# A change to a kernel

A Trainium2 kernel in raw Bass. Each change is traced through the code before it is run; then its result is given, and at the end why.

## The inputs

From the reference program:

~~~python
D_MODEL = 1024
BATCH = 1
SEQ = 1024
DEPTH = 2
DEC_BATCH = 8
DEC_SEQ = 1
PAST_LEN = 8192
PAGE_SIZE = 128
N_EVEN = (DEPTH + 1) // 2
N_ODD = DEPTH // 2
S5_WIDTH = D_MODEL // 2
S5_GROUP = 16
S5_GROUPS = S5_WIDTH // S5_GROUP
S5_STATE = 64
MLA_HEADS = 16
MLA_NOPE = 64
MLA_ROPE = 32
MLA_V = 64
MLA_Q_LORA = 384
MLA_KV_LORA = 256
MLA_THETA = 10000.0
MLA_SCALE = 1.0 / math.sqrt(MLA_NOPE + MLA_ROPE)
SWA_HEADS = 16
SWA_KV_HEADS = 4
SWA_HD = 64
SWA_GQ = SWA_HEADS // SWA_KV_HEADS
WINDOW = 128
ROT_DIM = SWA_HD // 4
ROPE_THETA = 500000.0
SWA_SCALE = 1.0 / math.sqrt(SWA_HD)
D_FF = 2816
CONV_W = 3
EPS = 1e-6
NEG = -1e30
Q_BLOCK = 128
EVEN_IN = S5_WIDTH + MLA_Q_LORA + MLA_KV_LORA + MLA_ROPE
EVEN_MIX = S5_WIDTH + MLA_HEADS * MLA_V
ODD_IN = (SWA_HEADS + 2 * SWA_KV_HEADS) * SWA_HD
ODD_MIX = SWA_HEADS * SWA_HD
kernel_name = 'hybrid_s5_mla_swa_convffn_step'
~~~

The reference program's inputs, by name, type and shape:

~~~text
x_prompt: float32 [1, 1024, 1024]
x_sample: float32 [8, 1, 1024]
page_table: int32 [8, 64]
state_s5_re: float32 [1, 8, 32, 64]
state_s5_im: float32 [1, 8, 32, 64]
cache_mla_ckv: float32 [1, 640, 128, 256]
cache_mla_krope: float32 [1, 640, 128, 32]
cache_swa_k: float32 [1, 8, 128, 4, 64]
cache_swa_v: float32 [1, 8, 128, 4, 64]
state_ffn_conv: float32 [2, 8, 2, 2816]
norm_mix: float32 [2, 1024]
norm_ffn: float32 [2, 1024]
final_norm: float32 [1024]
e_w_in: float32 [1, 1024, 1184]
e_s5_lam_re: float32 [1, 32, 64]
e_s5_lam_im: float32 [1, 32, 64]
e_s5_log_dt: float32 [1, 32]
e_s5_b_re: float32 [1, 32, 64, 16]
e_s5_b_im: float32 [1, 32, 64, 16]
e_s5_c_re: float32 [1, 32, 16, 64]
e_s5_c_im: float32 [1, 32, 16, 64]
e_s5_d: float32 [1, 512]
e_s5_w_glu: float32 [1, 512, 512]
e_s5_b_glu: float32 [1, 512]
e_q_norm: float32 [1, 384]
e_w_uq: float32 [1, 384, 16, 96]
e_kv_norm: float32 [1, 256]
e_w_uk: float32 [1, 256, 16, 64]
e_w_uv: float32 [1, 256, 16, 64]
e_w_out: float32 [1, 1536, 1024]
o_w_in: float32 [1, 1024, 1536]
o_sinks: float32 [1, 16]
o_w_out: float32 [1, 1024, 1024]
f_w_gate: float32 [2, 1024, 2816]
f_w_up: float32 [2, 1024, 2816]
f_conv_w: float32 [2, 3, 2816]
f_conv_b: float32 [2, 2816]
f_w_down: float32 [2, 2816, 1024]
~~~

## The kernel

This version passes the check below. Parts that the changes do not touch are left out, as marked.

~~~python
import math
from contextlib import ExitStack
import numpy as np
import concourse.bass as bass
from concourse import mybir
F32 = mybir.dt.float32
F32R = mybir.dt.float32r
I32 = mybir.dt.int32
ALU = mybir.AluOpType
ACT = mybir.ActivationFunctionType
AX = mybir.AxisListType.X
P = 128
D = 1024
KD = D // P
T = 1024
NS = 8
NT = T + NS
TT = NT // 3
QB = T // P
DFF = 2816
# ... lines 21 to 26 left out
NTILE5 = G5 * S5 // P
# ... lines 28 to 38 left out
class Chain:
    def __init__(self, eng, sem, start):
        self.eng, self.sem, self.n, self.local = eng, sem, start, 0
# ... lines 42 to 47 left out
    def link(self, ins):
        self.mark(ins)
        self.settle()
    def enter(self, i, per):
        self.base, self.local = self.n, 0
# ... lines 53 to 56 left out
class Slabs:
# ... lines 58 to 75 left out
    def split(self, pool, s, n, kc):
# ... lines 77 to 83 left out
        nc.gpsimd.tensor_tensor(self.lo[:, s, 0:kc, :], raw, hi.bitcast(F32),
                                ALU.subtract).then_inc(self.split_done[s], 1)
    def products(self, pe, s, n, kc, x_hi, x_lo, before=()):
# ... lines 87 to 99 left out
def build(nc, A, O):
    with ExitStack() as outer:
# ... lines 102 to 109 left out
        osb, _ = scope(outer)
# ... lines 111 to 125 left out
        dve_chain, act_chain, pool_chain = sem("dve_chain"), sem("act_chain"), sem("pool_chain")
        chain_at = {"dve": 0, "act": 0, "pool": 0}
        V = nc.vector
# ... lines 129 to 133 left out
            def _(sp):
                sp.dma_start(ident[:, :], A["ident"]).then_inc(const_in, 16)
                sp.dma_start(swap16[:, :], A["swap16"]).then_inc(const_in, 16)
                sp.dma_start(gains[:, :], A["gains"]).then_inc(const_in, 16)
                sp.dma_start(gq[:, :], A["gq"]).then_inc(const_in, 16)
                sp.wait_ge(const_in, CONST_LOADS * 16)
            @block.vector
            def _(dve):
                nc.vector.memset(ones[:, :], 1.0)
                nc.vector.memset(eps[:, :], EPS)
                for s in range(2):
                    dve.sem_inc(slabs.split_done[s], 1)
                    dve.sem_inc(slabs.mm_done[s], 1)
                    dve.sem_inc(slabs.free[s], 1)
# ... lines 148 to 159 left out
        def norm_dve(dve, i, m, x, gain, acc, sq):
            if gain is not None:
                dve.wait_ge(norm_hi, 8 * i + m + 1)
                V.scalar_tensor_tensor(out=lo(m), in0=x, scalar=gain, in1=hi(m).bitcast(F32),
                                       op0=ALU.mult, op1=ALU.subtract).then_inc(norm_lo, 1)
            if m:
# ... lines 166 to 168 left out
                V.tensor_tensor(acc, acc, sq, ALU.add).then_inc(norm_added, 1)
# ... lines 170 to 179 left out
        def norm_inverse(dve, ch, i):
            for t in range(3):
                dve.wait_ge(norm_root, 3 * i + t + 1)
                part = rstd[:, t * TT:(t + 1) * TT]
# ... lines 184 to 194 left out
        NPOW, LC = 10, 4
        NC5 = T // LC
# ... lines 197 to 199 left out
        pc, psn, nps = (small("s5_" + n, [P, NPOW, NTILE5]) for n in ("pc", "ps", "nps"))
        pw = small("s5_pow", [P, 2, LC + 1, NTILE5])
        dtv, mag, mag4, zr, zi, den, am, v1, v2, lr, th, va = (vec[:, q, :] for q in range(12))
        par_in, dt_done, th_done, trig_done = sem("s5_par_in"), sem("s5_dt_done"), sem("s5_th_done"), sem("s5_trig_done")
# ... lines 204 to 206 left out
        with ExitStack() as ctx:
# ... lines 208 to 224 left out
            with nc.Block() as block:
# ... lines 226 to 242 left out
                def _(pool):
                    with pool.Fori(0, 5) as i:
                        for s in range(2):
                            slabs.split(pool, s, i + n0, KD)
                @block.tensor
                def _(pe):
                    def lat_sums(i, a, *ts):
                        pe.wait_ge(lat_added, (2, 3)[i])
                        for t in ts:
# ... lines 252 to 266 left out
                def _(act):
                    ch = Chain(act, act_chain, chain_at["act"])
                    act.wait_ge(par_in, 16)
                    nc.scalar.activation(dtv, par[:, 2, :], ACT.Exp).then_inc(dt_done, 1)
                    act.wait_ge(th_done, 1)
                    nc.scalar.activation(mag, v1, ACT.Exp).then_inc(dt_done, 1)
                    act.wait_ge(th_done, 2)
                    nc.scalar.activation(psn[:, :, :], nps[:, :, :], ACT.Sin)
                    ch.link(nc.scalar.activation(pc[:, :, :], nps[:, :, :], ACT.Abs))
                    nc.scalar.activation(pc[:, :, :], pc[:, :, :], ACT.Sin, scale=-1.0,
                                         bias=halfpi[:, 0:1]).then_inc(trig_done, 1)
                    chain_at["act"] = ch.n
# ... lines 279 to 293 left out
                def _(dve):
                    ch = Chain(dve, dve_chain, chain_at["dve"])
                    def tt(out, a, b, op):
                        ch.link(V.tensor_tensor(out, a, b, op))
                    def ts(out, a, s1, s2, op0, op1=None):
                        ch.link(V.tensor_scalar(out, a, s1, s2, op0, op1) if op1 is not None
                                else V.tensor_scalar(out, a, s1, s2, op0))
                    V.memset(halfpi[:, :], float(np.pi / 2))
                    dve.wait_ge(par_in, 16)
                    li = par[:, 1, :]
                    ts(lr, par[:, 0, :], -1e-4, None, ALU.min)
                    dve.wait_ge(dt_done, 1)
                    V.tensor_tensor(v1, lr, dtv, ALU.mult).then_inc(th_done, 1)
                    tt(th, li, dtv, ALU.mult)
                    for j in range(NPOW):
                        m = V.tensor_scalar(psn[:, j, :], th, float(2 ** j), None, ALU.mult)
                    ch.link(m)
                    xa, k, r = (t[:, :, :] for t in (psn, pc, nps))
                    ts(k, xa, float(1 / (2 * np.pi)), MAGIC, ALU.mult, ALU.add)
                    ts(k, k, MAGIC, None, ALU.subtract)
                    for src, cc in ((xa, C1), (r, C2), (r, C3)):
                        ch.link(V.scalar_tensor_tensor(out=r, in0=k, scalar=-cc, in1=src, op0=ALU.mult, op1=ALU.add))
# ... lines 316 to 323 left out
                    def double(j, n0, n1):
                        n = n1 - n0
                        pcb, psb = (v[:, 2 + j, :].unsqueeze(2).broadcast_to((P, NTILE5, n)) for v in (pc, psn))
                        w = [t[:, 0:NTILE5 * n].rearrange("p (a b) -> p a b", b=n) for t in tmp]
                        c0, s0 = tab[:, 0, :, n0:n1], tab[:, 1, :, n0:n1]
                        step = 1 << j
                        V.tensor_tensor(w[0], c0, pcb, ALU.mult)
                        V.tensor_tensor(w[1], s0, psb, ALU.mult)
                        V.tensor_tensor(w[2], c0, psb, ALU.mult)
                        tt(w[3], s0, pcb, ALU.mult)
                        V.tensor_tensor(tab[:, 0, :, step + n0:step + n1], w[0], w[1], ALU.subtract)
                        tt(tab[:, 1, :, step + n0:step + n1], w[2], w[3], ALU.add)
                    def added(i, a, s, n):
# ... lines 337 to 339 left out
                        V.tensor_tensor(a[:, :], a[:, :], s[:, :], ALU.add).then_inc(lat_added, 1)
                    def scale(i, r, c0, cols, g0):
                        for t in range(3):
                            dve.wait_ge(lat_root, 3 * i + t + 1)
                            ch.mark(V.reciprocal(r[:, thirds[t]], r[:, thirds[t]]))
                        ch.settle()
                        for c in range(cols):
                            m = V.scalar_tensor_tensor(out=z[:, c0 + c, :], in0=z[:, c0 + c, :], scalar=gq[:, g0 + c:g0 + c + 1],
                                                       in1=r[:, :], op0=ALU.mult, op1=ALU.mult)
# ... lines 349 to 354 stand in the diff
                        double(j, 0, 1 << j)
                    evacuate(1)
                    double(6, 0, 64)
                    evacuate(2)
                    double(7, 0, 64)
                    evacuate(3)
# ... lines 361 to 374 left out
                    tt(kr_t[:, :], kr, kr_rot[:, 0, :], ALU.mult)
                    tt(kr_s[:, :], kr_s[:, :], kr_rot[:, 1, :], ALU.mult)
                    V.tensor_tensor(kr, kr_t[:, :], kr_s[:, :], ALU.add).then_inc(kr_done, 1)
                    evacuate(8)
                    evacuate(9)
                    chain_at["dve"] = ch.n
        mid = ExitStack()
        outer.enter_context(mid)
        zsb, _ = scope(mid)
        mix5 = zsb("mix5", [P, 4, NT])
        with ExitStack() as ctx:
# ... lines 386 to 388 left out
            bpow = sb("s5_bpow", [P, LC, 2, NTILE5, 32])
            wst = sb("s5_wst", [P, LC - 1, 2, 4, P])
            ca = sb("s5_ca", [P, LC, 2, NTILE5, 32])
            hh = late("s5_hh", [P, 2, 2, 4, NC5 + 4])
            kt = late("s5_kt", [P, LC, 4, P])
            g = late("s5_g", [P, 2, 4, NC5])
            blk, dd = few("s5_blk", [P, P]), few("s5_dd", [P, 4, P])
            last, sp_out = few("s5_last", [P, 2, NTILE5]), few("s5_pout", [P, 2, NTILE5])
            bus, dskip, h0 = few("s5_bus", [P, 2, NTILE5, NS]), few("s5_d", [P, 4]), few("s5_h0", [P, 2, NTILE5, NS])
            cw, czw = late("s5_c", [P, NTILE5, 2, 32]), late("s5_cz", [P, 2, NTILE5, 32])
            x8, hs, nhi = sb("s5_x8", [P, 4, NTILE5, NS]), few("s5_hs", [P, 2, NTILE5, NS]), few("s5_nhi", [P, NTILE5, NS])
            u4 = mix5[:, :, 0:T].rearrange("p m (j c) -> p m j c", j=LC)
            tm = [slabs.raw.rearrange("p s k c -> p (s k c)"), g.rearrange("p r k c -> p (r k c)"),
                  hh[:, 0].rearrange("p r k c -> p (r k c)"), hh[:, 1].rearrange("p r k c -> p (r k c)")]
            bank = ps("s5_bank", [P, 8, 512])
            u_ready, bt_done, bt_ev, bus_done, bus_ev = (sem("s5_" + n) for n in ("u_ready", "bt_done", "bt_ev", "bus_done", "bus_ev"))
            bpow_done, wst_done, wst_ev = sem("s5_bpow_done"), sem("s5_wst_done"), sem("s5_wst_ev")
            cz_done, kt_done, kt_ev, ca_done = sem("s5_cz_done"), sem("s5_kt_done"), sem("s5_kt_ev"), sem("s5_ca_done")
            s_done, s_read, h_done = sem("s5_s_done"), sem("s5_s_read"), sem("s5_h_done")
# ... lines 408 to 410 left out
            with nc.Block() as block:
                @block.sync
                def _(sp):
                    for dst, src in ((bw[:, :, :, :], "s5_b"), (cw[:, :, :, :], "s5_c"),
                                     (dskip[:, :], "s5_d"), (h0[:, :, :, :], "s5_h0")):
                        sp.dma_start(dst, A[src]).then_inc(par_in, 16)
                    sp.wait_ge(hs_done, 1)
                    store(sp, O["s5_s"].rearrange("r p s n -> p r s n"), hs[:, :, :, :])
# ... lines 419 to 424 stand in the diff
                    pe.wait_ge(par_in, 16 * 5)
                    for r in range(2):
                        for m in range(4):
                            mm = nc.tensor.transpose(bank[:, 4 + r, m * P:(m + 1) * P], bw[:, m, r, :], ident[:, :])
                    mm.then_inc(bt_done, 1)
                    for r in range(2):
                        for m in range(4):
                            for k in range(4):
                                mm = MM(bank[:, k, (r * 4 + m) * NS:(r * 4 + m + 1) * NS], bw[rows4[k], m, r, :],
                                        z[rows4[k], m, T:NT], start=True, stop=True)
                    mm.then_inc(bus_done, 1)
                    for l in range(1, LC):
# ... lines 437 to 439 left out
                            pe.wait_ge(bt_ev, 2)
                        if l == 3:
                            pe.wait_ge(wst_ev, 2)
                        for r in range(2):
                            for m in range(4):
                                mm = nc.tensor.transpose(bank[:, b0 + r, m * P:(m + 1) * P],
# ... lines 446 to 465 stand in the diff
                        for r in range(2):
                            for j in range(LC):
                                for k in range(4):
                                    l = LC - 1 - j
                                    w = bw[rows4[k], q, r, :] if l == 0 else wst[rows4[k], l - 1, r, q, :]
                                    mm = MM(bank[:, k, r * NC5:(r + 1) * NC5], w, u4[rows4[k], q, j, :],
                                            start=j == 0, stop=j == LC - 1)
# ... lines 473 to 478 stand in the diff
                            for b in range(2):
                                j0 = max(2 * b, l)
                                if j0 < 2 * b + 2:
                                    MM(bank[:, b0 + b, (j0 - 2 * b) * NC5:512], kt[:, l, q, :],
                                       u4[:, q, j0 - l:2 * b + 2 - l, :].rearrange("p a b -> p (a b)"),
                                       start=l == 0, stop=False)
                    def carried(q):
                        b0 = 4 + 2 * (q % 2)
                        if q == 0:
                            pe.wait_ge(ca_done, 1)
                        pe.wait_ge(h_done, q + 1)
                        for j in range(LC):
                            for r in range(2):
                                for k in range(4):
                                    mm = MM(bank[rows4[k], b0 + j // 2, (j % 2) * NC5:(j % 2 + 1) * NC5],
                                            ca[:, j, r, 4 * q + k, :], hh[:, q % 2, r, k, 3:NC5 + 3],
# ... lines 495 to 506 stand in the diff
                        for k in range(4):
                            MM(bank[rows4[k], 0, m * NS:(m + 1) * NS], cw[:, 4 * m + k, 0, :], hs[:, 0, 4 * m + k, :],
                               start=False, stop=False)
                        for k in range(4):
                            mm = MM(bank[rows4[k], 0, m * NS:(m + 1) * NS], cw[:, 4 * m + k, 1, :], nhi[:, 4 * m + k, :],
                                    start=False, stop=True)
                    mm.then_inc(ys_done, 1)
                @block.scalar
                def _(act):
                    ch = Chain(act, act_chain, chain_at["act"])
                    act.wait_ge(bt_done, 1)
                    for r in range(2):
                        nc.scalar.copy(bpow[:, 0, r, :, :].rearrange("p a b -> p (a b)"), bank[:, 4 + r, :]).then_inc(bt_ev, 1)
                    for m in range(4):
                        nc.scalar.copy(u4[:, m, :, :], z[:, m, 0:T].rearrange("p (c j) -> p j c", j=LC)).then_inc(u_ready, 1)
                    for l in range(1, LC):
# ... lines 523 to 526 left out
                    for q in range(4):
                        b0 = 4 + 2 * (q % 2)
                        act.wait_ge(y_done, q + 1)
                        nc.scalar.activation(mix5[:, q, 0:T].rearrange("p (c j) -> p j c", j=LC),
# ... lines 531 to 535 left out
                    chain_at["act"] = ch.n
                @block.vector
                def _(dve):
                    ch = Chain(dve, dve_chain, chain_at["dve"])
                    def tt(out, a, b, op):
                        ch.link(V.tensor_tensor(out, a, b, op))
                    def ts(out, a, s1, s2, op0, op1=None):
                        ch.link(V.tensor_scalar(out, a, s1, s2, op0, op1) if op1 is not None
                                else V.tensor_scalar(out, a, s1, s2, op0))
                    def upto(n):
                        dve.wait_ge(dve_chain, n)
                    ch.link(V.memset(blk[:, :], 0.0))
                    for k in range(4):
                        V.memset(blk[rows4[k], 32 * k:32 * k + 32], 1.0)
                    dve.wait_ge(par_in, 16 * 5)
                    li = par[:, 1, :]
                    for m in range(4):
                        V.tensor_scalar(dd[:, m, :], ident[:, :], dskip[:, m:m + 1], None, ALU.mult)
                    dve.wait_ge(bus_done, 1)
                    for m in range(2):
# ... lines 556 to 579 stand in the diff
                    by32 = lambda ap, n: ap.unsqueeze(3).broadcast_to((P, n, NTILE5, 32))
                    dve.wait_ge(bt_ev, 2)
                    p13r, p13i = by32(pw[:, 0, 1:LC, :], 3), by32(pw[:, 1, 1:LC, :], 3)
                    b0r, b0i = over(bpow[:, 0, 0], 3), over(bpow[:, 0, 1], 3)
                    V.tensor_tensor(ws(0, 3), b0r, p13r, ALU.mult)
                    V.tensor_tensor(ws(1, 3), b0i, p13i, ALU.mult)
                    V.tensor_tensor(ws(2, 3), b0r, p13i, ALU.mult)
                    tt(ws(3, 3), b0i, p13r, ALU.mult)
# ... lines 588 to 603 stand in the diff
                    V.tensor_tensor(t3(1), cw[:, :, 1, :], zb[1], ALU.mult)
                    V.tensor_tensor(t3(2), cw[:, :, 0, :], zb[1], ALU.mult)
                    tt(t3(3), cw[:, :, 1, :], zb[0], ALU.mult)
                    V.tensor_tensor(czw[:, 0], t3(0), t3(1), ALU.subtract)
# ... lines 608 to 630 stand in the diff
                        w = [bpow[:, t].rearrange("p r s c -> p (r s c)").rearrange("p (a b) -> p a b", b=NC5) for t in range(4)]
                        sr, si = bank[:, 0:4, 0:NC5], bank[:, 0:4, NC5:2 * NC5]
                        dve.wait_ge(s_done, q + 1)
                        V.tensor_tensor(w[0], tc, sr, ALU.mult)
                        ch.mark(V.tensor_tensor(w[1], tsn, si, ALU.mult))
                        first = ch.n
                        V.tensor_tensor(w[2], tc, si, ALU.mult)
                        ch.mark(V.tensor_tensor(w[3], tsn, sr, ALU.mult))
                        second = ch.n
                        upto(first)
                        ch.mark(V.tensor_tensor(w[0], w[0], w[1], ALU.add))
# ... lines 642 to 644 left out
                        ch.mark(V.tensor_tensor(w[2], w[2], w[3], ALU.subtract))
                        fourth = ch.n
                        for part, ready in ((0, third), (1, fourth)):
                            upto(ready)
                            for k in range(4):
                                m = V.tensor_tensor_scan(g[:, part, k, :], mag4[:, 4 * q + k:4 * q + k + 1].broadcast_to((P, NC5)),
                                                         w[2 * part][:, k, :], 0.0, ALU.mult, ALU.add)
# ... lines 652 to 657 left out
                        ch.mark(V.tensor_tensor(w[3], tc, g[:, 1], ALU.mult))
                        upto(ch.n - 1)
                        if q >= 2:
                            dve.wait_ge(y_done, q - 1)
                        V.tensor_tensor(hh[:, q % 2, 0, :, 4:NC5 + 4], w[0], w[2], ALU.subtract)
                        upto(ch.n)
# ... lines 664 to 669 stand in the diff
                        V.tensor_tensor(x8[:, 1], bus[:, 1], b8(zo), ALU.mult)
                        V.tensor_tensor(x8[:, 2], h0[:, 0], b8(a0), ALU.mult)
                        tt(x8[:, 3], h0[:, 1], b8(a1), ALU.mult)
                        V.tensor_tensor(x8[:, 0], x8[:, 0], x8[:, 1], op)
                        tt(x8[:, 2], x8[:, 2], x8[:, 3], op)
                        tt(hs[:, r], x8[:, 0], x8[:, 2], ALU.add)
                    ts(nhi[:, :, :], hs[:, 1], -1.0, None, ALU.mult)
                    dve.sem_inc(hs_done, 1)
                    for r, (a0, a1, op) in enumerate(((zr, zi, ALU.subtract), (zi, zr, ALU.add))):
                        V.tensor_tensor(v1, last[:, 0, :], a0, ALU.mult)
                        tt(v2, last[:, 1, :], a1, ALU.mult)
                        tt(sp_out[:, r, :], v1, v2, op)
                    dve.sem_inc(fin_done, 1)
                    chain_at["dve"] = ch.n
# ... lines 684 to 690 left out
                def _(sp):
                    sp.dma_start(wg[:, :, :, :], A["s5_wglu"].rearrange("m p k c -> p m k c")).then_inc(w_in, 16)
                    sp.dma_start(bg[:, :], A["s5_bglu"]).then_inc(w_in, 16)
                @block.tensor
                def _(pe):
                    pe.wait_ge(w_in, 32)
                    for m in range(4):
                        if m >= 2:
                            pe.wait_ge(gate_done, m - 1)
                        for t in range(3):
                            for k in range(4):
                                last_mm = nc.tensor.matmul(out[:, m % 2, t, 0:TT], wg[:, m, k, :],
                                                           mix5[:, k, t * TT:(t + 1) * TT], start=k == 0, stop=k == 3)
                        last_mm.then_inc(mm_done, 1)
                @block.scalar
                def _(act):
                    act.wait_ge(w_in, 32)
                    for m in range(4):
                        act.wait_ge(mm_done, m + 1)
                        nc.scalar.activation(gate[:, m, :].rearrange("p (a b) -> p a b", a=3), out[:, m % 2, :, 0:TT],
                                             ACT.Sigmoid, bias=bg[:, m:m + 1]).then_inc(gate_done, 1)
                @block.vector
                def _(dve):
                    dve.wait_ge(mm_done, 4)
                    for m in range(4):
                        dve.wait_ge(gate_done, m + 1)
                        nc.vector.tensor_tensor(mix5[:, m, :], mix5[:, m, :], gate[:, m, :], ALU.mult)
# ... lines 718 to 728 left out
        with ExitStack() as ctx:
# ... lines 730 to 738 left out
            over = sb("mla_over", [P, 1, P])
# ... lines 740 to 747 left out
            def unit(u):
                qd, big, hh = u // 4, u % 2, u // 2 % 2
                qb = ((0, 7), (1, 6), (2, 5), (3, 4))[qd % 4][big]
                return qd, big, hh, qb, 2 * (qd // 4) + hh
            def batches(u):
                qd, big, hh, qb, _ = unit(u)
                b = 6 * qd + 3 * hh + big
                return [(b + j, 4 * j, min(4, qb + 1 - 4 * j)) for j in range(1 + big)]
            def score(u):
                _, big, hh, qb, _ = unit(u)
                s = bank[:, 2 * hh:2 * hh + 2, :].rearrange("p a b -> p (a b)") if big else bank[:, 4, :]
                return s[:, 0:(qb + 1) * P]
            last_of = lambda pr: 4 * (pr // 2) + 2 + pr % 2
            split3 = lambda ap: ap.rearrange("p (a b) -> p a b", a=3)
            split2 = lambda ap: ap.rearrange("p (a b) -> p a b", a=2)
            with nc.Block() as block:
                @block.sync
                def _(sp):
                    sp.dma_start(mask[:, :, :], A["masks"]).then_inc(mask_in, 16)
                    sp.dma_start(rot[:, :, :], A["rot_mla"]).then_inc(rot_in, 16)
                    with sp.Fori(0, 4) as gi:
                        sp.wait_ge(proj, gi * NPROJ + 1)
                        sp.dma_start(wq[:, :, :], A["w_uq"][bass.ds(gi, 1)].rearrange("a p k c -> p (a k) c")).then_inc(w_in, 16)
                        sp.dma_start(wkv[:, :, :], A["w_ukv"][bass.ds(gi, 1)].rearrange("a p k c -> p (a k) c")).then_inc(w_in, 16)
                    sp.wait_ge(dve_ev, 4 * 5)
                    sp.dma_start(wukT[:, :, :], A["w_ukT"]).then_inc(dec_w_in, 16)
                    sp.dma_start(wuv[:, :, :], A["w_uv"]).then_inc(dec_w_in, 16)
                    sp.dma_start(sel[:, :], A["sel"]).then_inc(dec_w_in, 16)
                @block.gpsimd
                def _(pool):
                    with pool.Fori(0, 4) as gi:
                        for pr in range(NPAIR):
                            big = pr % 2
                            pool.wait_ge(rinv_done, gi * NPAIR + (pr + 1))
                            nc.gpsimd.tensor_tensor(diag[:, big], ident[:, :].unsqueeze(1).broadcast_to((P, 2, P)),
                                                    rinv[:, 2 * big:2 * big + 2].unsqueeze(2).broadcast_to((P, 2, P)),
                                                    ALU.mult).then_inc(diag_done, 1)
                @block.tensor
                def _(pe):
                    pe.sem_inc(proj, 1)
                    MM = nc.tensor.matmul
                    with pe.Fori(0, 4) as gi:
# ... lines 790 to 821 left out
                        def scores(u):
                            qd, big, hh, qb, h = unit(u)
# ... lines 824 to 827 left out
                            for c0 in range(0, (qb + 1) * P, 512):
                                c1 = min((qb + 1) * P, c0 + 512)
                                m = MM(score(u)[:, c0:c1], qg[:, h, qb * P:(qb + 1) * P], kg[:, h, c0:c1], start=True, stop=True)
                            m.then_inc(s_done, 1)
                        def turn(u):
                            qd, big, hh, qb, h = unit(u)
# ... lines 834 to 841 left out
                        def values(pr):
# ... lines 843 to 845 left out
                            pe.wait_ge(o_done, gi * NPAIR + (pr + 1))
# ... lines 847 to 851 left out
                            pe.wait_ge(diag_done, gi * NPAIR + (pr + 1))
# ... lines 853 to 869 left out
                def _(act):
                    act.sem_inc(exp_done, 1)
                    act.sem_inc(t_ev, 1)
                    with act.Fori(0, 4) as gi:
# ... lines 874 to 886 left out
                        def exponential(u):
                            qd, big, hh, qb, _ = unit(u)
# ... lines 889 to 891 left out
                            nc.scalar.activation(prob[big][:, hh, 0:(qb + 1) * P], score(u), ACT.Exp, scale=MLA_SCALE,
                                                 bias=nmx[:, u % 4:u % 4 + 1],
                                                 accum_out=rs[:, qd % 2, 2 * big + hh:2 * big + hh + 1]).then_inc(exp_done, 1)
                        def turned(u):
                            qd, big, hh, qb, _ = unit(u)
# ... lines 897 to 908 left out
                def _(dve):
# ... lines 910 to 916 left out
                    with dve.Fori(0, 4) as gi:
# ... lines 918 to 937 left out
                        def maximum(u):
                            qd, big, hh, qb, _ = unit(u)
# ... lines 940 to 945 left out
                        def inverse(pr):
                            big = pr % 2
                            dve.wait_ge(exp_done, gi * UNITS + (last_of(pr) + 2))
                            V.reciprocal(rinv[:, 2 * big:2 * big + 2],
                                         rs[:, pr // 2 % 2, 2 * big:2 * big + 2]).then_inc(rinv_done, 1)
                        def outputs(pr):
                            qd, big, _, qb, _ = unit(last_of(pr))
                            dve.wait_ge(pv_done, gi * NPAIR + (pr + 1))
                            ch.link(V.tensor_copy(over[:, 0, :], bank[:, 7, big * 256 + P:big * 256 + 2 * P]))
                            V.tensor_tensor(mixa[:, bass.ds(gi * 2 + qd // 4, 1), qb * P:(qb + 1) * P],
                                            bank[:, 7:8, big * 256:big * 256 + P], over[:, :, :], ALU.mult).then_inc(o_done, 1)
# ... lines 957 to 976 left out
        with ExitStack() as ctx:
# ... lines 978 to 1012 left out
            with nc.Block() as block:
                @block.sync
                def _(sp):
                    sp.dma_start(page_row[:, :], A["pages"].rearrange("(o n) p -> o (n p)", o=1)).then_inc(pages_in, 16)
                    sp.wait_ge(pages_in, 16)
                    with sp.Fori(0, NS) as n:
                        for c in range(NCH):
                            sp.wait_ge(pv_done, n * NCH + (c + 1))
                            _, numbers = nc.values_load_multi_w_load_instructions(
                                page_row[0:1, bass.ds(n * PAGES + c * CP, CP)], engines=[mybir.EngineType.SP],
                                min_val=0, max_val=POOL_PAGES - 1,
                                skip_runtime_bounds_check_because="page numbers name pages of the pool")
                            for pg, page in enumerate(numbers):
                                sp.dma_start(ck[:, c % SLOTS, pg, :], A["cache"][bass.ds(page, 1)].rearrange("a s c -> s (a c)")
                                             ).then_inc(page_in[(c % SLOTS) * NQ + pg // 4], 16)
                @block.tensor
                def _(pe):
                    MM = nc.tensor.matmul
# ... lines 1031 to 1126 left out
                def _(pool):
                    one = ones[:, 0:ROPE].unsqueeze(1).broadcast_to((P, CP, ROPE))
                    with pool.Fori(0, NS) as n:
                        for c in range(NCH):
                            for quad in range(NQ):
                                pool.wait_ge(page_in[(c % SLOTS) * NQ + quad], n * 128 + (c // SLOTS + 1) * 64)
                            pool.wait_ge(s_done, n * NCH * NQ + (c * NQ + 1))
                            nc.gpsimd.tensor_tensor(kr[:, c % 2], ck[:, c % SLOTS, :, KVL:CW], one, ALU.mult).then_inc(kr_done, 1)
# ... lines 1135 to 1179 left out
                def _(dve):
# ... lines 1181 to 1216 left out
                    def outputs(n, c):
# ... lines 1218 to 1222 left out
                        V.scalar_tensor_tensor(out=one(o_all[:, bass.ds(n, 1), :]), in0=one(o_all[:, bass.ds(n, 1), :]),
                                               scalar=decay[:, k], in1=bank[:, 6, 0:KVL],
                                               op0=ALU.mult, op1=ALU.add).then_inc(o_ev, 1)
# ... lines 1226 to 1253 left out
                    V.tensor_tensor(wts[:, :], m_all[:, :], bank[:, 5, 0:NS], ALU.subtract).then_inc(act_i, 1)
# ... lines 1255 to 1280 left out
        def ffn_sp(sp, layer, n):
            sp.dma_start(taps[:, :, :], A["f_taps"][layer]).then_inc(ffn_small_in, 16)
            sp.dma_start(past[:, :, :, :], A["f_past"][layer]).then_inc(ffn_small_in, 16)
            c0 = 0
            for gs in GROUPS:
# ... lines 1286 to 1294 left out
                n, c0 = n + gs + KD // 2, c0 + gs
# ... lines 1296 to 1338 left out
        def ffn_dve(dve, ch, layer, n, x, last):
# ... lines 1340 to 1344 left out
            c0 = 0
            for grp, gs in enumerate(GROUPS):
# ... lines 1347 to 1380 left out
                if grp + 1 < len(GROUPS):
                    with dve.Fori(0, KD // 2) as mi:
                        for s in range(2):
                            dve.wait_ge(slabs.mm_done[s], mi + (n + 2))
                            xm = x[:, bass.ds(mi * 2 + s, 1), :].rearrange("p o (a b) -> p (o a) b", a=3)
                            V.tensor_tensor(xm, xm, slabs.out[:, s, :, 0:TT], ALU.add).then_inc(slabs.free[s], 1)
                else:
                    for m in range(KD):
                        dve.wait_ge(slabs.mm_done[m % 2], n + m // 2 + 2)
                        V.tensor_tensor(v3(x[:, m, :]), v3(x[:, m, :]), slabs.out[:, m % 2, :, 0:TT],
                                        ALU.add).then_inc(slabs.free[m % 2], 1)
                        last(m)
                n, c0 = n + KD // 2, c0 + gs
# ... lines 1394 to 1427 left out
        def out_rests(dve, src, p, p0):
            for k in range(4):
                dve.wait_ge(part_hi, p0 + 4 * p + k + 1)
                V.tensor_tensor((mA_lo, mB_lo)[p % 2][:, k, :], src(k), (mA_hi, mB_hi)[p % 2][:, k, :].bitcast(F32),
                                ALU.subtract).then_inc(part_lo, 1)
# ... lines 1433 to 1436 left out
        def out_add(dve, n, m):
            dve.wait_ge(slabs.mm_done[m % 2], n + m // 2 + 2)
            V.tensor_tensor(v3(x[:, m, :]), v3(x[:, m, :]), slabs.out[:, m % 2, :, 0:TT],
                            ALU.add).then_inc(slabs.free[m % 2], 1)
# ... lines 1441 to 1459 left out
                def _(sp):
                    out_sp(sp, "e_w_out", 3, n_out)
                    ffn_sp(sp, 0, n_ffn)
                    with sp.Fori(0, 2) as i:
                        for s in range(2):
                            slabs.load(sp, s, i + n_in, KD, A["o_w_in"][bass.ds(i * 2 + s + 8, 1)].rearrange("a p k m -> p (a k) m"))
                    sp.wait_ge(slabs.free[0], n_in - 2)
                    sp.dma_start(rots[:, :, :], A["rot_swa"]).then_inc(rots_in, 16)
                    ffn_store(sp, 0)
                    with sp.Fori(0, 4) as i:
                        for s in range(2):
                            slabs.load(sp, s, i + (n_in + 2), KD, A["o_w_in"][bass.ds(i * 2 + s, 1)].rearrange("a p k m -> p (a k) m"))
                @block.gpsimd
                def _(pool):
                    out_pool(pool, 3, n_out)
                    ffn_pool(pool, n_ffn)
                    with pool.Fori(0, 6) as i:
                        for s in range(2):
                            slabs.split(pool, s, i + n_in, KD)
# ... lines 1479 to 1501 left out
                def _(act):
                    out_parts(act, src0[0], 0, n_out)
                    for k in range(KD):
                        act.dma_start(x[:, k, :], A["x"][k]).then_inc(norm_x_in[k], 16)
                    out_parts(act, src0[1], 1, n_out)
                    out_parts(act, src0[2], 2, n_out)
                    out_norm_act(act, 1, n_out + 8, gain_of(2))
                    norm_roots(act, 1, tot, D)
                    ffn_act(act, 0, n_ffn)
                    out_norm_act(act, 2, n_in - 4, gain_of(1))
                    norm_roots(act, 2, tot, D)
                    for v in range(4):
                        act.wait_ge(vt_done, v + 1)
                        nc.scalar.copy(vn[:, 2 * v:2 * v + 2, :].rearrange("p a b -> p (a b)"), extra[:, v % 2, :]).then_inc(vt_ev, 1)
# ... lines 1516 to 1548 left out
        with ExitStack() as ctx:
# ... lines 1550 to 1564 left out
            mx, m4, nm, dsm, rs, es, den, rinv = (sb("swa_" + n, [P, 2, 4]) for n in
# ... lines 1566 to 1580 left out
            with nc.Block() as block:
# ... lines 1582 to 1603 left out
                def _(pe):
                    MM = nc.tensor.matmul
# ... lines 1606 to 1659 left out
                def _(act):
# ... lines 1661 to 1675 left out
                    def outputs(i, j):
                        s, p, half = units[j]
                        c0 = 4 * p + 2 * half
# ... lines 1679 to 1696 left out
                def _(dve):
# ... lines 1698 to 1706 left out
                    def maximum(i, j):
# ... lines 1708 to 1717 left out
                        V.tensor_tensor(heads(dsm), sink, heads(m4), ALU.subtract).then_inc(mx_done, 1)
# ... lines 1719 to 1760 left out
            with nc.Block() as block:
                @block.sync
                def _(sp):
                    sp.dma_start(vc[:, :, :, :], A["swa_v"]).then_inc(in1, 16)
                @block.tensor
                def _(pe):
                    MM = nc.tensor.matmul
                    pe.wait_ge(in1, 16)
                    for n in range(NS):
                        for p in range(2):
                            for par in range(2):
                                c0 = (n * 2 + p) * 4
# ... lines 1773 to 1783 left out
                    MM(bank[:, 3, 0:P], ones[:, :], dg[:, :], start=True, stop=True).then_inc(pe1, 1)
                    pe.wait_ge(ac1, 1)
                    MM(bank[:, 4, 0:P], ones[:, :], s_sb[:, :], start=True, stop=True).then_inc(pe1, 1)
                    pe.wait_ge(in1, 32)
                    pe.wait_ge(dv1, 5)
                    for n in range(NS):
                        for p in range(2):
                            for par in range(2):
                                c0 = ((n * 2 + p) * 2 + par) * 4
# ... lines 1793 to 1797 left out
                def _(act):
                    act.wait_ge(dv1, 4)
                    for buf in (s_sb, pn, es1):
                        m = nc.scalar.activation(buf[:, :], buf[:, :], ACT.Exp)
                    m.then_inc(ac1, 1)
                @block.vector
                def _(dve):
# ... lines 1805 to 1831 left out
                    V.tensor_tensor(nh(es1[:, :]), sink, nh(m_all[:, :]), ALU.subtract).then_inc(dv1, 1)
# ... lines 1833 to 1850 left out
        with ExitStack() as ctx:
# ... lines 1852 to 1858 left out
            with nc.Block() as block:
                @block.sync
                def _(sp):
                    out_sp(sp, "o_w_out", 2, n_out)
                    ffn_sp(sp, 1, n_ffn)
                    ffn_store(sp, 1)
                    for t in range(3):
                        for k in range(0, KD, 2):
                            sp.wait_ge(y_done, t * KD + k + 2)
                            store(sp, O["y"][k:k + 2, :, thirds[t]].rearrange("k p t -> p k t"), x[:, k:k + 2, thirds[t]])
                    sp.wait_ge(out_sem, stores[0])
                @block.gpsimd
                def _(pool):
                    out_pool(pool, 2, n_out)
                    ffn_pool(pool, n_ffn)
                @block.tensor
                def _(pe):
                    out_pe(pe, 2, n_out, parts_at[0])
                    sums = lambda i, *t: lambda: [norm_sums(pe, i, acc, tot, q) for q in t]
                    pair = lambda i: ({**paced(pe, i), 6: lambda: (pe.wait_ge(norm_lo, 8 * i + 7), sums(i, 0, 1)())}, {2: sums(i, 2)})
                    ffn_pe(pe, 1, n_ffn, *pair(3))
                    pe.wait_ge(slabs.free[0], n_end + 1)
                    for t in range(3):
                        pe.wait_ge(norm_added, 7 * 4 + 7)
                        nc.tensor.matmul(end(t), ones[:, :], acc[:, thirds[t]], start=True, stop=True).then_inc(norm_sum, 1)
                @block.scalar
                def _(act):
                    out_parts(act, src1[0], 0, n_out)
                    out_parts(act, src1[1], 1, n_out)
                    out_norm_act(act, 3, n_out + 4, gain_of(3))
                    norm_roots(act, 3, tot, D)
                    ffn_act(act, 1, n_ffn)
                    out_norm_act(act, 4, n_end - 4, None)
                    norm_roots(act, 4, end, D)
                @block.vector
                def _(dve):
# ... lines 1895 to 1905 left out
                    for t in range(3):
                        dve.wait_ge(norm_root, 3 * 4 + t + 1)
                        part = rstd[:, thirds[t]]
# ... lines 1909 to 1990 left out
def kernel(**inputs):
# ... lines 1992 to 2001 left out
    R = {k: np.asarray(r["out_" + k]) for k in outs}
# ... lines 2003 to 2006 left out
    pc = R["p_conv"].transpose(0, 3, 2, 1).reshape(2, 1, 2, DFF)
# ... lines 2008 to 2016 left out
~~~

## The check

Each version is built for the chip and then run in the instruction-level simulator with its race detector on. The run must end, and the outputs must be finite and agree with the reference within bounds. A version can fail by a data race, a semaphore race, a deadlock, NaN or inf, wrong values, a read of memory that it has not written, or a refusal by the build. The simulator fills memory that was never written with NaN and refuses most reads of bytes that still belong to an earlier tile.

## Change 1, to the kernel above

~~~diff
--- before.py
+++ after.py
@@ -349,6 +349,33 @@
                         m.then_inc(lat_done, 1)
                     evacuate(0)
                     dve.wait_ge(trig_done, 1)
+                    dve.wait_ge(dt_done, 2)
+                    pr, pi = (lambda e: pw[:, 0, e, :]), (lambda e: pw[:, 1, e, :])
+                    ar, ai = pr(1), pi(1)
+                    V.tensor_tensor(ar, mag, pc[:, 0, :], ALU.mult)
+                    V.tensor_tensor(v1, mag, mag, ALU.mult)
+                    tt(ai, mag, psn[:, 0, :], ALU.mult)
+                    tt(mag4, v1, v1, ALU.mult)
+                    def power(e, a, b):
+                        V.tensor_tensor(v1, pr(a), pr(b), ALU.mult)
+                        V.tensor_tensor(v2, pi(a), pi(b), ALU.mult)
+                        V.tensor_tensor(va, pr(a), pi(b), ALU.mult)
+                        tt(am, pi(a), pr(b), ALU.mult)
+                        tt(pr(e), v1, v2, ALU.subtract)
+                        tt(pi(e), va, am, ALU.add)
+                    power(2, 1, 1)
+                    power(3, 2, 1)
+                    power(4, 2, 2)
+                    V.tensor_tensor(v1, lr, lr, ALU.mult)
+                    V.tensor_tensor(v2, li, li, ALU.mult)
+                    ts(am, ar, 1.0, None, ALU.subtract)
+                    tt(den, v1, v2, ALU.add)
+                    ch.link(V.reciprocal(den, den))
+                    for out, a, b, op in ((zr, am, ai, ALU.add), (zi, ai, am, ALU.subtract)):
+                        V.tensor_tensor(v1, a, lr, ALU.mult)
+                        tt(v2, b, li, ALU.mult)
+                        tt(v1, v1, v2, op)
+                        tt(out, v1, den, ALU.mult)
                     V.memset(tab[:, 0, :, 0:1], 1.0)
                     ch.link(V.memset(tab[:, 1, :, 0:1], 0.0))
                     for j in range(6):
@@ -419,6 +446,19 @@
                     sp.wait_ge(fin_done, 1)
                     store(sp, O["s5_p"].rearrange("r p s -> p r s"), sp_out[:, :, :])
                     sp.wait_ge(out_sem, stores[0])
+                @block.gpsimd
+                def _(pool):
+                    ch = Chain(pool, pool_chain, chain_at["pool"])
+                    part = tm[0][:, 0:LC * 512].rearrange("p (l s c) -> p l s c", l=LC, c=32)
+                    powers = [pw[:, r, 1:LC + 1, :].unsqueeze(3).broadcast_to((P, LC, NTILE5, 32)) for r in range(2)]
+                    coef = [czw[:, r].unsqueeze(1).broadcast_to((P, LC, NTILE5, 32)) for r in range(2)]
+                    pool.wait_ge(cz_done, 1)
+                    for r, op in ((0, ALU.add), (1, ALU.subtract)):
+                        nc.gpsimd.tensor_tensor(ca[:, :, r, :, :], coef[r], powers[0], ALU.mult)
+                        ch.link(nc.gpsimd.tensor_tensor(part, coef[1 - r], powers[1], ALU.mult))
+                        ch.link(nc.gpsimd.tensor_tensor(ca[:, :, r, :, :], ca[:, :, r, :, :], part, op))
+                    pool.sem_inc(ca_done, 1)
+                    chain_at["pool"] = ch.n
                 @block.tensor
                 def _(pe):
                     MM = nc.tensor.matmul
@@ -446,20 +486,10 @@
                                                          bpow[:, l, r, 4 * m:4 * m + 4, :].rearrange("p a b -> p (a b)"),
                                                          ident[:, :])
                         mm.then_inc(wst_done, 1)
-                    pe.wait_ge(cz_done, 1)
-                    pe.wait_ge(bus_ev, 1)
-                    for l in range(LC):
-                        for m in range(4):
-                            for r in range(2):
-                                mm = MM(bank[:, l, m * P:(m + 1) * P],
-                                        bpow[:, l, r, 4 * m:4 * m + 4, :].rearrange("p a b -> p (a b)"),
-                                        czw[:, r, 4 * m:4 * m + 4, :].rearrange("p a b -> p (a b)"),
-                                        start=r == 0, stop=r == 1)
-                        mm.then_inc(kt_done, 1)
                     def states(q):
                         if q == 0:
                             pe.wait_ge(u_ready, 4)
-                            pe.wait_ge(kt_ev, LC)
+                            pe.wait_ge(bus_ev, 1)
                             pe.wait_ge(wst_ev, 6)
                         else:
                             pe.wait_ge(s_read, q)
@@ -473,6 +503,8 @@
                         mm.then_inc(s_done, 1)
                     def local(q):
                         b0 = 4 + 2 * (q % 2)
+                        if q == 0:
+                            pe.wait_ge(kt_ev, LC)
                         if q >= 2:
                             pe.wait_ge(y_gelu, q - 1)
                         for l in range(LC):
@@ -495,12 +527,20 @@
                                             start=False, stop=r == 1 and j % 2 == 1)
                         mm.then_inc(y_done, 1)
                     states(0)
-                    local(0)
-                    for q in range(1, 4):
-                        states(q)
+                    pe.wait_ge(cz_done, 1)
+                    for l in range(LC):
+                        for m in range(4):
+                            for r in range(2):
+                                mm = MM(bank[:, 4 + l, m * P:(m + 1) * P],
+                                        bpow[:, l, r, 4 * m:4 * m + 4, :].rearrange("p a b -> p (a b)"),
+                                        czw[:, r, 4 * m:4 * m + 4, :].rearrange("p a b -> p (a b)"),
+                                        start=r == 0, stop=r == 1)
+                        mm.then_inc(kt_done, 1)
+                    for q in range(4):
+                        if q < 3:
+                            states(q + 1)
                         local(q)
-                        carried(q - 1)
-                    carried(3)
+                        carried(q)
                     pe.wait_ge(hs_done, 1)
                     for m in range(4):
                         MM(bank[:, 0, m * NS:(m + 1) * NS], dd[:, m, :], z[:, m, T:NT], start=True, stop=False)
@@ -556,24 +596,8 @@
                         q = V.tensor_copy(bus[:, m, :, :].rearrange("p (a k) n -> p k a n", k=4),
                                           bank[:, 0:4, m * 4 * NS:(m + 1) * 4 * NS].rearrange("p k (a n) -> p k a n", n=NS))
                     q.then_inc(bus_ev, 1)
-                    dve.wait_ge(trig_done, 1)
-                    dve.wait_ge(dt_done, 2)
                     pr, pi = (lambda e: pw[:, 0, e, :]), (lambda e: pw[:, 1, e, :])
                     ar, ai = pr(1), pi(1)
-                    V.tensor_tensor(ar, mag, pc[:, 0, :], ALU.mult)
-                    V.tensor_tensor(v1, mag, mag, ALU.mult)
-                    tt(ai, mag, psn[:, 0, :], ALU.mult)
-                    tt(mag4, v1, v1, ALU.mult)
-                    def power(e, a, b):
-                        V.tensor_tensor(v1, pr(a), pr(b), ALU.mult)
-                        V.tensor_tensor(v2, pi(a), pi(b), ALU.mult)
-                        V.tensor_tensor(va, pr(a), pi(b), ALU.mult)
-                        tt(am, pi(a), pr(b), ALU.mult)
-                        tt(pr(e), v1, v2, ALU.subtract)
-                        tt(pi(e), va, am, ALU.add)
-                    power(2, 1, 1)
-                    power(3, 2, 1)
-                    power(4, 2, 2)
                     wide = lambda ap: ap.rearrange("p l s -> p (l s)")
                     ws = lambda t, n: tm[t][:, 0:n * 512].rearrange("p (l s c) -> p l s c", l=n, c=32)
                     over = lambda ap, n: ap.unsqueeze(1).broadcast_to((P, n, NTILE5, 32))
@@ -588,16 +612,6 @@
                     V.tensor_tensor(bpow[:, 1:LC, 0, :, :], ws(0, 3), ws(1, 3), ALU.subtract)
                     tt(bpow[:, 1:LC, 1, :, :], ws(2, 3), ws(3, 3), ALU.add)
                     dve.sem_inc(bpow_done, 3)
-                    V.tensor_tensor(v1, lr, lr, ALU.mult)
-                    V.tensor_tensor(v2, li, li, ALU.mult)
-                    ts(am, ar, 1.0, None, ALU.subtract)
-                    tt(den, v1, v2, ALU.add)
-                    ch.link(V.reciprocal(den, den))
-                    for out, a, b, op in ((zr, am, ai, ALU.add), (zi, ai, am, ALU.subtract)):
-                        V.tensor_tensor(v1, a, lr, ALU.mult)
-                        tt(v2, b, li, ALU.mult)
-                        tt(v1, v1, v2, op)
-                        tt(out, v1, den, ALU.mult)
                     zb = [v.unsqueeze(2).broadcast_to((P, NTILE5, 32)) for v in (zr, zi)]
                     t3 = lambda t: tm[t][:, 0:512].rearrange("p (s c) -> p s c", c=32)
                     V.tensor_tensor(t3(0), cw[:, :, 0, :], zb[0], ALU.mult)
@@ -608,23 +622,15 @@
                     tt(t3(2), t3(2), t3(3), ALU.add)
                     ts(czw[:, 1], t3(2), -1.0, None, ALU.mult)
                     dve.sem_inc(cz_done, 1)
-                    p14r, p14i = by32(pw[:, 0, 1:LC + 1, :], 4), by32(pw[:, 1, 1:LC + 1, :], 4)
-                    c0, c1 = over(czw[:, 0], 4), over(czw[:, 1], 4)
-                    V.tensor_tensor(ws(0, 4), c0, p14r, ALU.mult)
-                    V.tensor_tensor(ws(1, 4), c1, p14i, ALU.mult)
-                    V.tensor_tensor(ws(2, 4), c1, p14r, ALU.mult)
-                    tt(ws(3, 4), c0, p14i, ALU.mult)
-                    V.tensor_tensor(ca[:, :, 0, :, :], ws(0, 4), ws(1, 4), ALU.add)
-                    V.tensor_tensor(ca[:, :, 1, :, :], ws(2, 4), ws(3, 4), ALU.subtract).then_inc(ca_done, 1)
-                    for l in range(LC):
-                        dve.wait_ge(kt_done, l + 1)
-                        m = V.tensor_tensor(kt[:, l], bank[:, l, :].rearrange("p (m c) -> p m c", m=4),
-                                            blk[:, :].unsqueeze(1).broadcast_to((P, 4, P)), ALU.mult)
-                        if l == 0:
-                            ch.link(m)
-                            m = V.tensor_tensor(kt[:, 0], kt[:, 0], dd[:, :, :], ALU.add)
-                        m.then_inc(kt_ev, 1)
-                    dve.wait_ge(ca_done, 1)
+                    def products_of_steps():
+                        for l in range(LC):
+                            dve.wait_ge(kt_done, l + 1)
+                            m = V.tensor_tensor(kt[:, l], bank[:, 4 + l, :].rearrange("p (m c) -> p m c", m=4),
+                                                blk[:, :].unsqueeze(1).broadcast_to((P, 4, P)), ALU.mult)
+                            if l == 0:
+                                ch.link(m)
+                                m = V.tensor_tensor(kt[:, 0], kt[:, 0], dd[:, :, :], ALU.add)
+                            m.then_inc(kt_ev, 1)
                     V.memset(hh[:, :, :, :, 0:4], 0.0)
                     for q in range(4):
                         tc, tsn = tab[:, 0, 4 * q:4 * q + 4, :], tab[:, 1, 4 * q:4 * q + 4, :]
@@ -664,6 +670,8 @@
                         ch.link(V.tensor_tensor(hh[:, q % 2, 1, :, 4:NC5 + 4], w[1], w[3], ALU.add))
                         dve.sem_inc(h_done, 1)
                         V.tensor_copy(last[:, :, 4 * q:4 * q + 4], hh[:, q % 2, :, :, NC5 + 3])
+                        if q == 0:
+                            products_of_steps()
                     b8 = lambda v: v.unsqueeze(2).broadcast_to((P, NTILE5, NS))
                     for r, (zs, zo, a0, a1, op) in enumerate(((zr, zi, ar, ai, ALU.subtract), (zi, zr, ai, ar, ALU.add))):
                         V.tensor_tensor(x8[:, 0], bus[:, 0], b8(zs), ALU.mult)
~~~

### Trace

1. The hunks, in order.
- Hunk 1, first block's vector stream: adds the computation of `pw`, `mag4`, `den`, `zr`, `zi`, with scratch `v1`, `v2`, `va`, `am`. It waits `trig_done` and `dt_done` 2.
- Hunk 2, second block: adds a GpSimd stream that waits `cz_done`, writes `ca` and `part` (a view of `tm[0]`, which is `slabs.raw`), links on `pool_chain` and increments `ca_done`.
- Hunk 3, tensor: removes the `kt` matmuls into banks 0 to 3. `states(0)` now waits `bus_ev` instead of `kt_ev`.
- Hunk 4, tensor: `local(0)` waits `kt_ev` LC.
- Hunk 5, tensor: the `kt` matmuls come after `states(0)`, into banks 4 to 7. The loop becomes `states(q + 1)`, `local(q)`, `carried(q)`.
- Hunk 6, vector: removes the power computation from the second block.
- Hunk 7, vector: removes the `zr`/`zi` computation.
- Hunk 8, vector: removes the `ca` computation and the wait on `ca_done`. The `kt` evacuation becomes `products_of_steps()`, reading banks 4 to 7.
- Hunk 9, vector: calls `products_of_steps()` at the end of trip q = 0.

2. Hunk 1: could ScalarE still be reading `v1` when `V.tensor_tensor(v1, mag, mag, ALU.mult)` overwrites it? ScalarE reads `v1` once, in `activation(mag, v1, ACT.Exp).then_inc(dt_done, 1)`, the second `dt_done` increment. The vector engine has waited `dt_done` 2. `pc[:, 0]` and `psn[:, 0]` are final once `trig_done` is 1; the psn activation precedes the linked Abs and the final Sin on the same engine. That closes it for `mag` as well.

3. Hunk 1, the chains. `tt(mag4, v1, v1)` reads `v1` after the linked `tt(ai, ...)`, which was issued later than the `v1` write. In `power`, the fourth product is linked before the two combinations, and `pi(e)` is linked before the next call. `ts(am, ar, 1.0, ...)` reads `ar`, produced many links earlier. `den` is linked before its reciprocal, which is linked too. `pw`, `zr`, `zi` and `mag4` are declared before the first block's inner scope, and `li` is defined earlier in the same stream. The second block keeps its own definitions of `pr`, `pi`, `ar`, `ai`. These names and values hold.

4. Hunk 2: who else touches `tm[0]`? The vector engine uses `ws(0, 3)` and `t3(0)`; the last read is `V.tensor_tensor(czw[:, 0], t3(0), t3(1), ALU.subtract)`, issued before two linked instructions and then `dve.sem_inc(cz_done, 1)`. After that the printed vector lines leave `tm[0]` alone, because the old `ws(0, 4)` went away. `part` takes 4*512 = 2048 elements, as `ws(0, 4)` did. Within the stream, the product into `part` is linked before `ca` is updated, and that update is linked before trip r = 1 rewrites `part`. The first product into `ca` carries no mark of its own. The Trainium skill's GPSIMD page warns that consecutive Pool instructions do not synchronise different Q7 cores. Here each core reads only the partitions it wrote, and the wait follows a later instruction on the same core. No operand is in PSUM.

5. Values of `ca`. Before: part 0 is c0*pr + c1*pi, part 1 is c1*pr - c0*pi. Now r = 0 gives `coef[0]*powers[0] + coef[1]*powers[1]` and r = 1 gives `coef[1]*powers[0] - coef[0]*powers[1]`. They agree. `carried(0)` waits `ca_done` 1, and only Pool increments it, once.

6. Hunks 3 and 5, the banks. `states(0)` writes banks 0 to 3, formerly holding the `bus` products; `bus_ev` 1 covers their evacuation. The `kt` matmuls write banks 4 to 7, last used by the transposes for `wst`; `wst_ev` 6 (three steps, two parts) in `states(0)` precedes them. While they run, the vector engine reads `sr` and `si` from banks 0 to 3, which are different banks.

7. Waits by hand, for deadlock. PE does `states(0)` (`s_done` 1), then `kt` (`kt_done` 4), then `states(1)` waiting `s_read` 1. Vector trip q = 0 needs only `s_done` 1, then gives `h_done` 1, then `products_of_steps()` takes `kt_done` 1 to 4 and gives `kt_ev` 4. PE goes on through `local(0)` and `carried(0)` (`y_done` 1). Vector q = 2 needs `y_done` 1, q = 3 needs `y_done` 2; PE reaches `carried(1)` after `states(2)`, which needs `s_read` 2. At the last trip q = 3 skips `states`, and `carried(3)` needs `h_done` 4. The `s_read` increments are left out, but nothing in this order adds a cycle. `local(1)` overwrites banks 6 and 7 after `kt_ev` 4. No hang.

8. Moved reads in hunk 5: the `kt` matmuls read `bpow[:, l, r, 4 * m:4 * m + 4, :]` for l = 0 to 3 and `czw`. Who writes `bpow` after that? The vector loop has `w = [bpow[:, t].rearrange(...) for t in range(4)]`. Each `bpow[:, t]` is 2*16*32 = 1024 elements, seen as 4 by 256. So the rotation scratch `w[0]` to `w[3]` is exactly `bpow[:, 0]` to `bpow[:, 3]`, all four of the matrices the `kt` matmuls read.

9. What orders the two? Before the change the vector engine waited `kt_done` 1 to 4 before the loop, and PE issued `kt` before `states(0)`, so `s_done` 1 also came after every `kt` read. Afterwards the vector path from `cz_done` is: define `products_of_steps`, `V.memset(hh[:, :, :, :, 0:4], 0.0)`, then q = 0 with `dve.wait_ge(s_done, q + 1)`, i.e. 1, and `V.tensor_tensor(w[0], tc, sr, ALU.mult)`. The value 1 comes from `mm.then_inc(s_done, 1)` at the end of `states(0)`, before the first `kt` matmul is issued. The `kt_done` waits sit only in `products_of_steps()`, after `w[0]` to `w[3]` have been written.

10. Could another wait close it? `cz_done` runs from vector to PE, the wrong direction. `bpow_done`, `wst_done` and `wst_ev` belong to earlier reads of `bpow` for the transposes. The diff hunk and the printed line that defines `w` are adjacent, and the products that write `w[0]` to `w[3]` are printed in full, so no missing line stands between the `s_done` wait and those writes. PE has 4*4*2 = 32 matmuls over `bpow` still to issue when `s_done` reaches 1. The Trainium skill's architecture overview says engines run in parallel and synchronise only through semaphores. The write of `bpow[:, 0]` and its read for l = 0 are unordered, likewise for 1, 2 and 3.

11. Remaining places. `g` and `hh`, as `tm[1]` to `tm[3]`, are vector scratch whose last scratch reads are linked before `cz_done`, so the memset and scans are safe. `products_of_steps()` writes `kt`, which PE reads after `kt_ev` 4. `blk` and `dd` are written far earlier on the vector engine. These hold.

12. The forecast is a data race on `bpow`: the vector engine's trip q = 0 rotation scratch against the tensor engine's `kt` matmul operands. The missing order exists on every schedule. If the values were reached they could also be wrong, since `kt` might be built from scratch data, but the unordered accesses are met first. Nothing found points to a refusal, a hang or a bad address.

Verdict before the run: it fails with a data race (chance of passing: 3 in 100).

### Result

The version failed with a data race.

~~~text
RaceCondition: Single-core race (core 0)
WRITE(sb_s5_bpow_1290) without proper synchronization with prior op READ(sb_s5_bpow_1290) which is PE instruction #826, but this WRITE is only synchronized with PE instructions through #825.
Prior Instruction I-1442 :  PE Matmult wait:S[s5_cz_done]>=1 out=[dt.float32@ps_s5_bank_set+2048:[[4096, 128], [1, 128]]] in=[dt.float32@sb_s5_cz_1304_set:[[1024, 128], [1, 128]], dt.float32@sb_s5_bpow_1290_set:[[4096, 128], [1, 128]]] start_tensor_calc=True stop_tensor_calc=False tile_size=(128, 128) tile_position=(0, 0) 
Current Instruction I-1837 : DVE TensorTensor wait:S[s5_s_done]>=1 out=[dt.float32@sb_s5_bpow_1290_set:[[4096, 128], [1, 1024]]] in=[dt.float32@sb_s5_tab_84_set:[[8192, 128], [1, 1024]], dt.float32@ps_s5_bank_set:[[4096, 128], [512, 4], [1, 256]]] op=AluOpType.mult 
~~~

## Trying a fix

Step 9 found it: I-1837 is the vector's `w[0]` product, waiting only `s5_s_done` >= 1; PE #826 (I-1442) is the first `kt` matmul, beyond #825. Every `w` write needs all `bpow` reads finished: one `kt_done` wait to `LC` before the loop supplies that.

~~~diff
--- before.py
+++ after.py
@@ -633,4 +633,5 @@
                             m.then_inc(kt_ev, 1)
                     V.memset(hh[:, :, :, :, 0:4], 0.0)
+                    dve.wait_ge(kt_done, LC)
                     for q in range(4):
                         tc, tsn = tab[:, 0, 4 * q:4 * q + 4, :], tab[:, 1, 4 * q:4 * q + 4, :]
~~~

`kt_done` reaches `LC` only when the last matmul reading `bpow` has completed, so all four scratch views become free. The new risk is a cycle, but the tensor engine needs only `cz_done` and earlier increments for `states(0)` and these matmuls, and the vector has given them. The later waits in `products_of_steps()` pass at once. Banks, counts and the Pool stream stay as traced; a hidden fault in left-out lines is the remaining doubt. Chance of passing: 90 in 100.

The patched version passed the check.

The run confirms that the fault is gone in the simulator; the patched version was not run on a chip. The patch cures it but gives up the overlap of trip 0's rotation with the `kt` matmuls. "Every `w` write needs all `bpow` reads finished" is false: `w[0]` needs only `kt_done` 1. "The vector has given them" is also false: ScalarE gives `u_ready`. Waits for `kt_done` 1 to 4, each placed before the first write of `w[0]` to `w[3]` in turn, would order each write after the reads of its own bytes; that version was not run.

## Why change 1 failed

The rule comes from the message and the architecture page: engines run in parallel and only semaphores order them, so scratch that another engine reads may be overwritten only after a wait that covers its last reads. Before the change, the `kt_done` waits stood ahead of the loop, and `s_done` also followed the `kt` matmuls. A chip could build `kt` from overwritten operands; that harm is not run.

The trace in hindsight. The forecast was right, by the right cause. Steps 8 to 10 decided it.

Step 11 is false in "last scratch reads are linked before `cz_done`": the read of `t3(1)`, which lies in `tm[1]`, is a bare `V.tensor_tensor(czw[:, 0], ...)`. Two later linked instructions stand between it and `cz_done`.

Step 6 rests partly on left-out lines: `b0` of the transposes and the increments of `wst_ev`. Step 7 names the left-out `s_read` increments. The patched version keeps the GpSimd stream, the bank moves and the other waits, so its pass finds no fault there, for the simulator only.

To carry over. When reads by one engine are moved behind the increment that another engine waits on, list every later write to those operands, including scratch views under another name. Check that each such write follows a wait that covers the moved reads of its bytes, through their own increment or one ordered after them.
